# A change to a kernel

A Trainium2 kernel in raw Bass. Each change is traced through the code before it is run; then its result is given, and at the end why.

## The inputs

From the reference program:

~~~python
D_MODEL = 1024
BATCH = 1
SEQ = 256
DEPTH = 1
NORM_EPS = 1e-5
ATT_HEAD_DIM = 128
ATT_HEADS_PER_GROUP = 4
DILATED_GROUPS = ((128, 1), (512, 4), (2048, 16))
N_ATT_GROUPS = len(DILATED_GROUPS)
N_ATT_HEADS = N_ATT_GROUPS * ATT_HEADS_PER_GROUP
ATT_OUT_WIDTH = ATT_HEADS_PER_GROUP * ATT_HEAD_DIM
REL_BUCKETS = 32
REL_MAX_DIST = 2048
RET_HEADS = 4
RET_DK = 128
RET_DV = 256
RET_CHUNK = 128
ROPE_BASE = 10000.0
PROJ_SPLITS = (
    N_ATT_HEADS * ATT_HEAD_DIM, N_ATT_HEADS * ATT_HEAD_DIM, N_ATT_HEADS * ATT_HEAD_DIM,
    RET_HEADS * RET_DK, RET_HEADS * RET_DK,
    RET_HEADS * RET_DV, RET_HEADS * RET_DV,
    D_MODEL, D_MODEL,
)
PROJ_WIDTH = sum(PROJ_SPLITS)
PROJ_OFFSETS = tuple(int(v) for v in np.cumsum(PROJ_SPLITS)[:-1])
N_EXPERTS = 32
TOP_K = 4
D_EXPERT = 1024
SWIGLU_LIMIT = 7.0
SWIGLU_ALPHA = 1.702
MOE_BLOCK = 256
kernel_name = "hybrid_dilated_retention_moe_block"
_drawn_inputs = setup_inputs
def setup_inputs(seed: int = 0) -> dict:
    key = jax.random.key(seed)
    ks = jax.random.split(key, 16)
    D = D_MODEL
    nrm = jax.random.normal
    ret_w = RET_HEADS * RET_DV
    return {
        "x": nrm(ks[0], (BATCH, SEQ, D), jnp.float32),
        "norm_mix_g": 1.0 + 0.02 * nrm(ks[1], (DEPTH, D), jnp.float32),
        "w_in": nrm(ks[2], (DEPTH, D, PROJ_WIDTH), jnp.float32) * D ** -0.5,
        "rel_bias": 0.5 * nrm(ks[3], (REL_BUCKETS, N_ATT_HEADS), jnp.float32),
        "w_att_branch": nrm(ks[4], (DEPTH, ATT_OUT_WIDTH, D), jnp.float32) * ATT_OUT_WIDTH ** -0.5,
        "w_ret_branch": nrm(ks[5], (DEPTH, ret_w, D), jnp.float32) * ret_w ** -0.5,
        "w_out": nrm(ks[6], (DEPTH, D, D), jnp.float32) * D ** -0.5,
        "norm_ffn_g": 1.0 + 0.02 * nrm(ks[7], (DEPTH, D), jnp.float32),
        "w_router": nrm(ks[8], (DEPTH, D, N_EXPERTS), jnp.float32) * D ** -0.5,
        "b_router": 0.01 * nrm(ks[9], (DEPTH, N_EXPERTS), jnp.float32),
        "w1": nrm(ks[10], (DEPTH, N_EXPERTS, D, 2 * D_EXPERT), jnp.float32) * D ** -0.5,
        "b1": 0.01 * nrm(ks[11], (DEPTH, N_EXPERTS, 2 * D_EXPERT), jnp.float32),
        "w2": nrm(ks[12], (DEPTH, N_EXPERTS, D_EXPERT, D), jnp.float32) * D_EXPERT ** -0.5,
        "b2": 0.01 * nrm(ks[13], (DEPTH, N_EXPERTS, D), jnp.float32),
        "norm_final_g": 1.0 + 0.02 * nrm(ks[14], (D,), jnp.float32),
    }
def setup_inputs(seed=0):
    import zlib
    import numpy as np
    out = dict(_drawn_inputs(seed))
    spreads = {}
    factors = {'b1': 8.0, 'b2': 8.0, 'norm_final_g': 2.874}
    for name, (base, spread) in spreads.items():
        noise = np.random.default_rng([zlib.crc32(name.encode()), seed]).standard_normal(out[name].shape)
        drawn = base * np.exp(spread * noise) if base else spread * noise
        out[name] = jnp.asarray(drawn.astype(out[name].dtype))
    for name, factor in factors.items():
        out[name] = (out[name] * factor).astype(out[name].dtype)
    return out
~~~

## The kernel

This version passes the check below. Parts that the changes do not touch are left out, as marked.

~~~python
from contextlib import ExitStack
import numpy as np
import concourse.bass as bass
from concourse import mybir
ALU = mybir.AluOpType
ACT = mybir.ActivationFunctionType
AX = mybir.AxisListType
F32 = mybir.dt.float32
F32R = mybir.dt.float32r
BF16 = mybir.dt.bfloat16
I32 = mybir.dt.int32
U32 = mybir.dt.uint32
P = 128
D = 1024
T = 256
KC = D // P
TT = T // P
EPS = 1e-5
HALF = 512
SLOTS = 4
GROUPS = 3
N_ATT_HEADS = SLOTS * GROUPS
WINDOWS = ((128, 1), (512, 4), (2048, 16))
ATT_SCALE = 128.0 ** -0.5
REL_BUCKETS, REL_MAX_DIST = 32, 2048
MASKED = -1.0e30
RH = 4
DV = 256
N_EXP = 32
TOP_K = 4
F = 1024
CAP = 64
FQ = F // P
LIMIT = 7.0
ALPHA = 1.702
MAX_EXTRA = 16
W1_UNITS = 4
W1_ROWS = KC // W1_UNITS
# ... lines 39 to 44 stand in the diff
N_UNITS = N_EXP * E_UNITS
BIAS_ROWS = 3 * N_EXP
GROUP_COLS = [0, 512, 1024, 1536, 2048, 2560, 4608, 5120,
              3072, 3584, 4096, 5632, 6144, 6656, 7168,
              7680, 8192, 8704, 9216]
N_GROUPS = len(GROUP_COLS)
QK_GROUPS = 8
W_BUFS = 2
UNITS = 4
LAST_UNIT = N_GROUPS * UNITS
BRANCH_UNITS = 12
LAST_BRANCH = LAST_UNIT + BRANCH_UNITS
BRANCH_DONE = [LAST_UNIT + 2, LAST_UNIT + 6, LAST_UNIT + 8, LAST_UNIT + 12]
def host_constants():
    f = np.float32
    p = np.arange(P)
    t = np.arange(T)
    ident = np.eye(P, dtype=f)
    inv = (f(10000.0) ** (-np.arange(0, P, 2, dtype=f) / f(P))).astype(f)
    ang = (t.astype(f)[:, None] * inv[None]).astype(f)
    cos = np.repeat(np.cos(ang).T, 2, axis=0).astype(f)
# ... lines 66 to 70 left out
    before = (p[:, None] < p[None, :]).astype(f)
# ... lines 72 to 88 left out
    return {"c_early": early, "c_lasting": lasting, "c_decay": decay, "c_onehot": onehot,
            "c_mask": mask, "c_item": item, "c_expert": e_of}
def hybrid_block_kernel(nc, x_in, g_mix, w_in, rel_bias, w_att, w_ret, w_out, g_ffn, w_router, b_router,
                        w1, b1, w2, b2, g_final, c_early, c_lasting, c_decay, c_onehot, c_mask, c_item,
                        c_expert, out):
    with ExitStack() as ctx:
        def sb(name, shape, dt=F32):
            return ctx.enter_context(nc.sbuf_tensor(name, shape, dt))
        def sem(name):
            return ctx.enter_context(nc.semaphore(name))
        ps = ctx.enter_context(nc.psum_tensor("ps", [P, 8, HALF], F32))
        psf = ps[:, :, :].rearrange("p b n -> p (b n)")
        def bank(b, n=1):
            return psf[:, b * HALF:(b + n) * HALF]
        w1_ring = sb("w1_ring", [P, KC, 2 * F])
        w1_ring_end = nc.sbuf_base
        w2_ring = sb("w2_ring", [P, FQ, D])
        w1_flat = w1_ring[:, :, :].rearrange("p k n -> p (k n)")
        w2_flat = w2_ring[:, :, :].rearrange("p k n -> p (k n)")
        win = [w1_flat[:, b * KC * HALF:(b + 1) * KC * HALF].rearrange("p (k n) -> p k n", k=KC)
               for b in range(W_BUFS)]
        w_parts = nc.alloc_sbuf_tensor_at("w_parts", [P, UNITS, 2, 2, HALF], F32R, offset=w1_ring_end - 4 * UNITS * 4 * HALF)
        A_QK = sb("A_QK", [P, 8192 + 2048])
# ... lines 112 to 117 stand in the diff
        mergedT_hi = nc.alloc_sbuf_tensor_at("mergedT_hi", [P, KC, T], F32R, offset=nc.sbuf_base - 4 * 2304)
        x_parts = nc.alloc_sbuf_tensor_at("x_parts", [P, 3 * TT, D], BF16, offset=nc.sbuf_base - 4 * 2304)
        gr = sb("gr", [P, TT, D])
        mergedT_lo = nc.alloc_sbuf_tensor_at("mergedT_lo", [P, KC, T], F32R, offset=nc.sbuf_base - 4 * TT * D)
        attT_hi = sb("attT_hi", [P, SLOTS, T], F32R)
        xb = sb("xb", [P, TT, D])
        hT_apart = (nc.sbuf_base - 4 * TT * D - hT_at) // 4
        hT_both = nc.alloc_sbuf_tensor_at("hT_both", [P, hT_apart + KC * T], F32R, offset=hT_at)
        hT_hi = hT_both[:, 0:KC * T].rearrange("p (k t) -> p k t", k=KC)
        hT_lo = hT_both[:, hT_apart:hT_apart + KC * T].rearrange("p (k t) -> p k t", k=KC)
        behind_xb = nc.alloc_sbuf_tensor_at("behind_xb", [P, UNIT_WORDS], F32, offset=nc.sbuf_base - 4 * UNIT_WORDS)
        gain = sb("gain", [P, D])
        attT_lo = nc.alloc_sbuf_tensor_at("attT_lo", [P, SLOTS, T], F32R, offset=nc.sbuf_base - 4 * D)
        lasting = sb("lasting", [P, 5 * P])
        before_bf = sb("before_bf", [P, P], BF16)
        ones_bf = sb("ones_bf", [P, P], BF16)
        wr_sb = sb("wr_sb", [P, KC, N_EXP])
        br_sb = sb("br_sb", [P, N_EXP])
        item_sb = sb("item_sb", [1, P])
        expert_sb = sb("expert_sb", [P, N_EXP])
        g_col = sb("g_col", [P, KC])
# ... lines 139 to 144 left out
        qk = A_QK[:, 0:8192].rearrange("p (g c t) -> p g c t", g=QK_GROUPS, c=4)
        early = A_QK[:, 8192:8192 + 2 * T]
        cosT, sinT = early[:, 0:T], early[:, T:2 * T]
        xn = A_QK[:, 4096:6144].rearrange("p (t n) -> p t n", t=TT)
        gateA = A_QK[:, 0:2048].rearrange("p (t n) -> p t n", t=TT)
        gateR = A_QK[:, 2048:4096].rearrange("p (t n) -> p t n", t=TT)
        watt = A_QK[:, 6144:10240].rearrange("p (c n) -> p c n", c=4)
# ... lines 152 to 157 left out
        tab_sb = w2_flat[0:N_ATT_HEADS, 7168:7552]
        ptb = A_PT[:, 0:2304].rearrange("p (b g q) -> p b g q", b=2, g=GROUPS)
        toep = w2_flat[:, 0:3072].rearrange("p (h c) -> p h c", h=N_ATT_HEADS)
        decay = w2_flat[:, 3072:4096].rearrange("p (h i) -> p h i", h=RH)
        probs = w2_flat[:, 4096:6400].rearrange("p (b g k) -> p b g k", b=2, g=GROUPS)
        st = w2_flat[:, 6400:7936].rearrange("p (h i) -> p h i", h=RH)
        swapped = [w2_flat[:, 6400 - 1152 * i:7424 - 1152 * i] for i in range(2)]
        merged = gr[:, :, :].rearrange("p a n -> p (a n)").rearrange("p (h t n) -> p h t n", h=2, t=TT)
        wret = w2_flat.rearrange("p (k n) -> p k n", k=KC)
        xT = [A_W[:, 5120 - 1024 * t:6144 - 1024 * t].rearrange("p (k q) -> p k q", k=KC) for t in range(TT)]
        squares = A_W[:, 0:2048].rearrange("p (t d) -> p t d", t=TT)
        junk = w2_flat[:, 0:D]
# ... lines 170 to 201 left out
        bias_f = w2_flat[0:BIAS_ROWS, 4096:7168]
# ... lines 203 to 232 left out
        s_small = sem("router_loaded")
# ... lines 234 to 236 left out
        s_win = [[sem(f"w_in_loaded{b}_{half}") for half in range(2)] for b in range(W_BUFS)]
        s_wh = sem("w_in_high_parts")
        s_wl = sem("w_in_low_parts")
# ... lines 240 to 307 left out
        s_xte1 = sem("second_tile_x_transposed_stored")
        s_lo = sem("residual_low_parts")
        s_bf = sem("bf16_tables_ready")
        class Steps:
            def __init__(self, name):
                self.w1_used = sem(f"{name}_w1_used")
                self.w2_used = sem(f"{name}_w2_used")
                self.sel1 = sem(f"{name}_first_bias_row_chosen")
                self.sel2 = sem(f"{name}_second_bias_row_chosen")
                self.slots = sem(f"{name}_slots_ready")
                self.wslots = sem(f"{name}_gated_slots_ready")
                self.gathered = sem(f"{name}_scales_then_tokens_gathered")
                self.scales = sem(f"{name}_scales_ready")
                self.x = sem(f"{name}_x_stored")
                self.g = sem(f"{name}_gate_clamped")
                self.sig = sem(f"{name}_sigmoid_done")
                self.act = sem(f"{name}_act_ready")
                self.at = sem(f"{name}_act_transposed")
                self.ate = sem(f"{name}_act_transposed_stored")
                self.ye = sem(f"{name}_y_stored")
                self.sw = sem(f"{name}_scatter_transposed")
# ... lines 329 to 337 stand in the diff
        s_extra2 = [sem(f"extra_w2_loaded{u}") for u in range(W2_UNITS)]
        def w1_part(n):
# ... lines 340 to 354 stand in the diff
        HALF_UNITS = 3
        OUT_DONE = LAST_BRANCH + KC - 1
        def w1_number(e, u):
            return u if e == 0 else W1_UNITS + E_UNITS * (e - 1) + u
# ... lines 359 to 372 stand in the diff
            return rows_of(view)[:, :, ::-1]
# ... lines 374 to 382 stand in the diff
        def unit_views(u):
            raw = win[u // UNITS % W_BUFS][:, 2 * (u % UNITS):2 * (u % UNITS) + 2, :]
            return raw, w_parts[:, u % UNITS, 0], w_parts[:, u % UNITS, 1]
        def branch_views(r):
            h, n = divmod(r, UNITS + 2)
            cols = slice(h * HALF, (h + 1) * HALF)
            raw = watt[:, 2 * n:2 * n + 2, cols] if n < 2 else wret[:, 2 * n - 4:2 * n - 2, cols]
            return raw, w_parts[:, r % UNITS, 0], w_parts[:, r % UNITS, 1]
        def wout_views(k):
            parts = w_parts[:, k if k < UNITS else k % 2, :, :, :].rearrange("p m a n -> p m (a n)")
            return wout[:, k, :], parts[:, 0], parts[:, 1]
        block = ctx.enter_context(nc.Block())
        @block.sync
        def _(sp):
            for t in range(TT):
                sp.dma_start(xb[:, t, :], x_in[t * P:(t + 1) * P, :]).then_inc(s_x[t], 16)
            for u in range(UNITS):
                rows = slice(2 * u * P, 2 * (u + 1) * P)
                sp.dma_start(win[0][:, 2 * u:2 * u + 2, :],
                             w_in[rows, GROUP_COLS[0]:GROUP_COLS[0] + HALF].rearrange("(k p) n -> p k n", p=P))\
                    .then_inc(s_quarter[u], 16)
            def load_win(g):
                if g >= W_BUFS:
                    sp.wait_ge(s_wl, UNITS * (g - W_BUFS + 1))
# ... lines 407 to 410 left out
            for g in range(1, 17):
# ... lines 412 to 418 left out
                if g in (9, 10):
                    sp.wait_ge(s_bias, 12)
                    sp.wait_ge(s_tab, 16)
                    sp.wait_ge(s_qk, g - 2)
                    raw = A_QK[:, (g - 3) * 1024:(g - 2) * 1024]
                    for odd in range(2):
                        sp.dma_start(swapped[g - 9][odd::2, :], raw[1 - odd::2, :]).then_inc(s_rotm, 16)
                if g == 2:
                    for part in range(3):
                        rows = slice(part * N_EXP, (part + 1) * N_EXP)
                        sp.dma_start(bias_f[rows, 0:2 * F], b1).then_inc(s_bload, 16)
                        sp.dma_start(bias_f[rows, 2 * F:2 * F + D], b2).then_inc(s_bload, 16)
            sp.wait_ge(s_rs, RH)
            sp.dma_start(watt, w_att.rearrange("(k p) n -> p k n", p=P)).then_inc(s_watt, 16)
            load_win(17)
            sp.wait_ge(s_ro, TT)
            for half in range(2):
                sp.dma_start(wret[:, 4 * half:4 * half + 4, :],
                             w_ret[half * HALF:(half + 1) * HALF, :].rearrange("(k p) n -> p k n", p=P))\
                    .then_inc(s_wret, 16)
# ... lines 439 to 447 stand in the diff
            sp.dma_start(wout[:, 5:8, :], w_out[5 * P:D, :].rearrange("(k p) n -> p k n", p=P)).then_inc(s_woutb, 16)
            sp.wait_ge(s_wl, LAST_BRANCH)
            load_w1(sp, 0, 2, 2)
            load_w1(sp, 0, 3, 3)
            sp.wait_ge(s_wu, LAST_BRANCH)
            load_w1(sp, 1, 0, 4)
            load_w1(sp, 1, 1, 5)
# ... lines 455 to 502 stand in the diff
            n = sp.value_load(list_i[0:1, 0:1], min_val=0, max_val=MAX_EXTRA)
            with sp.If(n > 0):
                with sp.Fori(0, n) as i:
                    sp.wait_ge(s_scattered, i + N_EXP + 1)
                    e = sp.value_load(list_i[0:1, bass.ds(i + 32, 1)], min_val=0, max_val=N_EXP - 1)
                    for u in range(W1_UNITS):
                        sp.dma_start(w1_tile(w1_part(u)), w1_source(e, u)).then_inc(s_extra1[u], 16)
                    for u in range(W2_UNITS):
                        sp.dma_start(w2_tile(w2_part(u)), w2_source(e, u)).then_inc(s_extra2[u], 16)
            for n, (t, h, cols) in enumerate(HALVES):
                sp.wait_ge(s_fin, n + 1)
                sp.dma_start(out[t * P:(t + 1) * P, cols], xb[:, t, cols]).then_inc(s_out, 16)
            sp.wait_ge(s_out, 16 * 2 * TT)
        @block.gpsimd
        def _(pool):
            pool.memset(ones_bf[:, :], 1.0).then_inc(s_const, 1)
            pool.memset(warm, 1.0).then_inc(s_const, 1)
            pool.memset(eps_col, EPS).then_inc(s_const, 1)
            pool.wait_ge(s_last, 16)
            pool.tensor_copy(before_bf[:, :], lasting[:, P:2 * P]).then_inc(s_bf, 1)
            pool.wait_ge(s_bload, 96)
            for c in range(3):
# ... lines 525 to 528 left out
                for part in (1, 2):
                    rows = slice(part * N_EXP, (part + 1) * N_EXP)
                    pool.wait_ge(s_bias, 4 * c + part)
                    pool.tensor_tensor(bias_f[rows, cols], bias_f[rows, cols], bias[rows, cols], ALU.subtract)\
                        .then_inc(s_rest_b, 1)
                    pool.wait_ge(s_rest_b, 3 * c + part)
                    pool.tensor_copy(bias[rows, cols], bias_f[rows, cols]).then_inc(s_bias, 1)
                rows = slice(2 * N_EXP, 3 * N_EXP)
                pool.wait_ge(s_bias, 4 * c + 3)
                pool.tensor_tensor(bias_f[rows, cols], bias_f[rows, cols], bias[rows, cols], ALU.subtract)\
                    .then_inc(s_rest_b, 1)
                pool.wait_ge(s_rest_b, 3 * c + 3)
                pool.tensor_copy(bias[rows, cols], bias_f[rows, cols]).then_inc(s_bias, 1)
# ... lines 542 to 570 left out
        def _(act):
            def store_projection(g):
                b = 2 * (g % 2)
                act.wait_ge(s_wu, UNITS * (g + 1))
                if g == 0:
                    act.activation(turned(A_QK[:, 0:1024]), rows_of(bank(b, 2)), ACT.Copy).then_inc(s_qk, 1)
# ... lines 577 to 587 left out
                else:
                    to = (gateA, gateR)[(g - 15) // 2][:, :, (g - 15) % 2 * HALF:((g - 15) % 2 + 1) * HALF]
                    act.activation(to, ps[:, b:b + 2, :], ACT.Sigmoid).then_inc(s_proje, 1)
            def high(u):
                raw, hi, _ = unit_views(u)
# ... lines 593 to 616 left out
                act.wait_ge(s_ht, b + 1)
                act.wait_ge(s_gcol, 1)
                for c in range(2 * b, 2 * b + 2):
                    last = act.activation(hT_hi[:, c, :], ps[:, 4 + b, (c % 2) * T:(c % 2 + 1) * T], ACT.Copy,
                                          scale=gmix_col[:, c:c + 1])
                last.then_inc(s_hte, 1)
            raw, hi, _ = unit_views(0)
            act.wait_ge(s_quarter[0], 16)
            act.activation(hi[:, 0, :], raw[:, 0, :], ACT.Copy).then_inc(s_w0, 1)
            act.wait_ge(s_ht, 1)
            act.wait_ge(s_gcol, 1)
            act.activation(hT_hi[:, 0, :], ps[:, 4, 0:T], ACT.Copy, scale=gmix_col[:, 0:1]).then_inc(s_w0, 1)
            act.activation(hi[:, 1, :], raw[:, 1, :], ACT.Copy).then_inc(s_wh, 1)
            act.activation(hT_hi[:, 1, :], ps[:, 4, T:2 * T], ACT.Copy, scale=gmix_col[:, 1:2]).then_inc(s_hte, 1)
            act.wait_ge(s_h, 1)
            act.activation(xn[:, 1, HALF:D], xb[:, 1, HALF:D], ACT.Copy, scale=rstd[:, 1:2]).then_inc(s_ha, 1)
            high(1)
            high_tokens(1)
            high(2)
            high_tokens(2)
            high(3)
# ... lines 638 to 651 stand in the diff
            store_and_split(2)
            act.wait_ge(s_tab, 16)
            act.dma_start(toep, bass.AP(scratch.tensor, 0, [[1, P], [384, N_ATT_HEADS], [1, T]])).then_inc(s_toep, 16)
            for g in range(3, 5):
                store_and_split(g)
            def exps(s):
                act.wait_ge(s_max, s + 1)
                act.activation(probs[:, s % 2, :, 0:P], probs[:, s % 2, :, 0:P], ACT.Exp,
                               bias=negmax[:, 2 * s:2 * s + 1], accum_out=denom[:, 2 * s:2 * s + 1]).then_inc(s_exp, 1)
                act.activation(probs[:, s % 2, :, P:384], probs[:, s % 2, :, P:384], ACT.Exp,
                               bias=negmax[:, 2 * s + 1:2 * s + 2],
                               accum_out=denom[:, 2 * s + 1:2 * s + 2]).then_inc(s_exp, 1)
            def store_pt(s):
                for g in range(GROUPS):
                    act.wait_ge(s_pt, GROUPS * s + g + 1)
                    if s >= 2:
                        act.wait_ge(s_pv, s - 1)
                    act.activation(ptb[:, s % 2, g, :], ps[:, 4 + g, 0:384], ACT.Copy).then_inc(s_pte, 1)
            for g in range(5, 10):
                store_and_split(g)
            exps(0)
# ... lines 673 to 690 left out
            def high_branch(r):
                raw, hi, _ = branch_views(r)
                act.wait_ge(*((s_watt, 16) if r % (UNITS + 2) < 2 else (s_wret, 32)))
                act.wait_ge(s_wu, LAST_UNIT + r - UNITS + 1)
                act.activation(hi, raw, ACT.Copy).then_inc(s_wh, 1)
            def high_out(k):
                raw, hi, _ = wout_views(k)
# ... lines 698 to 712 left out
            act.dma_start(gain[:, :], bass.AP(g_final.tensor, 0, [[0, P], [1, D]])).then_inc(s_gain, 16)
# ... lines 714 to 758 left out
            def store_act(s, i):
                act.wait_ge(s.at, i + 1)
# ... lines 761 to 771 left out
            act.wait_ge(main.at, N_EXP)
# ... lines 773 to 789 left out
        def _(pe):
# ... lines 791 to 797 left out
            def keep_busy(count):
                for _ in range(count):
# ... lines 800 to 816 left out
            def tokens_both(k):
                row = hT_both[:, k * T:(k + 1) * T]
                return bass.AP(row.tensor, row.offset, [row.ap[0], [hT_apart, 2], [1, T]])
            def project(g, behind_first_row=None):
# ... lines 821 to 827 left out
                for u in range(UNITS):
                    pe.wait_ge(s_wl, UNITS * g + u + 1)
                    for kk in range(2):
                        k = 2 * u + kk
                        first, last = k == 0, k == KC - 1
                        hi, lo = w_parts[:, u, 0, kk, :], w_parts[:, u, 1, kk, :]
                        if g < 8:
                            for c in range(4):
                                o = ps[:, 2 * b + c, :].rearrange("p (a t) -> p a t", a=2)
                                wh, wl = hi[:, c * P:(c + 1) * P], lo[:, c * P:(c + 1) * P]
                                pe.matmul(o, wh, tokens_both(k), start=first, stop=False, skip_group_check=True)
                                mm = pe.matmul(o[:, 0, :], wl, hT_hi[:, k, :], start=False, stop=last,
                                               skip_group_check=True)
                        else:
                            for t in range(TT):
                                hh, hl = hT_hi[:, k, t * P:(t + 1) * P], hT_lo[:, k, t * P:(t + 1) * P]
                                pe.matmul(bank(b + t), hh, hi, start=first, stop=False)
# ... lines 845 to 849 left out
            def project_first():
                def products(u, w, tokens, opens, closes, rows=range(2)):
                    for kk in rows:
# ... lines 853 to 859 left out
                for u in range(UNITS):
# ... lines 861 to 872 left out
                    pe.wait_ge(s_wl, u + 1)
# ... lines 874 to 951 left out
            def branch_unit(r, first_bank, hi_of, lo_of, k0, n_k):
                pe.wait_ge(s_wl, LAST_UNIT + r + 1)
# ... lines 954 to 987 left out
            def add_out(k, t, half):
                mh, ml = mergedT_hi[:, k, t * P:(t + 1) * P], mergedT_lo[:, k, t * P:(t + 1) * P]
                _, wh, wl = wout_views(k)
# ... lines 991 to 1002 left out
            def logits(t, ks):
                for k in ks:
                    rows = wr_sb[:, k, :].rearrange("p (a e) -> p a e", a=1).broadcast_to([P, 4, N_EXP])
                    mm = pe.matmul(ps[:, t, 0:P].rearrange("p (a e) -> p a e", a=4), xT[t][:, k, :], rows,
                                   start=(k == 0), stop=(k == KC - 1))
                return mm
            def fill(b, count):
                for _ in range(count):
                    pe.matmul(ps[:, b, P:2 * P], ones_bf[:, :], ones_bf[:, :], start=True, stop=True)
            for k in range(KC - 1):
                pe.wait_ge(s_ml, k // 2 + 1)
                pe.wait_ge(s_wl, LAST_BRANCH + k + 1)
# ... lines 1015 to 1024 left out
            pe.wait_ge(s_wl, LAST_BRANCH + KC)
# ... lines 1026 to 1074 left out
            def gather_first():
                pe.wait_ge(main.slots, 1)
                for part, (ready, count) in enumerate(((s_hi, 2 * TT), (s_mid, 2), (s_lo, 2))):
                    pe.wait_ge(ready, count)
# ... lines 1079 to 1086 left out
                        scales.then_inc(main.gathered, 1)
                mm.then_inc(main.gathered, 1)
            def hidden_unit(flat, u, row_done=None):
                tile = w1_tile(flat)
                for j in range(W1_ROWS):
                    k = u * W1_ROWS + j
                    for c in range(4):
                        o = ps[CAP * (c % 2):CAP * (c % 2) + CAP, c // 2, :]
                        mm = pe.matmul(o, XT[:, k, :], tile[:, j, c * HALF:(c + 1) * HALF],
                                       start=(k == 0), stop=(k == KC - 1))
                    if j == 0 and row_done is not None:
                        mm.then_inc(row_done, 1)
                return mm
            def hidden_bias(s, i):
                pe.wait_ge(s.sel1, i + 1)
                for c in range(4):
                    o = ps[CAP * (c % 2):CAP * (c % 2) + CAP, c // 2, :]
                    pe.matmul(o, sel1[0:BIAS_ROWS, :], bias[:, c * HALF:(c + 1) * HALF], start=False, stop=False)
            def hidden(i, first, rounds=0, row_done=None, behind_unit=None):
                if row_done is None:
                    pe.wait_ge(main.x, i + 1)
# ... lines 1108 to 1115 stand in the diff
                    if u == (0 if row_done is None else 2):
                        hidden_bias(main, i)
                    if behind_unit is not None and u == behind_unit[0]:
                        behind_unit[1]()
            def hidden_extra(i):
                pe.wait_ge(extra.x, i + 1)
                for u in range(W1_UNITS):
                    pe.wait_ge(s_extra1[u], i * 16 + 16)
                    hidden_unit(w1_part(u), u).then_inc(extra.w1_used, 1)
                    if u == 0:
                        hidden_bias(extra, i)
            def transpose_act(s, i):
                pe.wait_ge(s.act, i + 1)
                for j in range(4):
                    mm = pe.transpose(ps[:, 2, j * P:(j + 1) * P], act_sb[:, j * P:(j + 1) * P], ident)
                mm.then_inc(s.at, 1)
            def transpose_slots(s, i):
                pe.wait_ge(s.wslots, i + 1)
                for t in range(TT):
                    mm = pe.transpose(ps[:, 2, t * P:(t + 1) * P], s_w[:, t, :], ident)
                mm.then_inc(s.sw, 1)
            def down_bias(s, i):
                pe.wait_ge(s.sel2, i + 1)
                pe.wait_ge(s.ate, i + 1)
                for c in range(2):
                    pe.matmul(ps[CAP * c:CAP * c + CAP, 3, :], sel2[0:BIAS_ROWS, :],
                              bias[:, 2 * F + c * HALF:2 * F + (c + 1) * HALF], start=True, stop=False)
            def down_row(flat, q):
                for c in range(2):
                    lhs = actT[:, (q % 4) * P + (q // 4) * CAP:(q % 4) * P + (q // 4) * CAP + CAP]
                    mm = pe.matmul(ps[CAP * c:CAP * c + CAP, 3, :], lhs,
                                   w2_tile(flat)[:, q % W2_ROWS, c * HALF:(c + 1) * HALF],
                                   start=False, stop=(q == FQ - 1))
                return mm
            def down_unit(flat, u):
                for q in range(u * W2_ROWS, (u + 1) * W2_ROWS):
                    mm = down_row(flat, q)
                return mm
# ... lines 1154 to 1168 stand in the diff
                        hidden_bias(main, N_EXP - 1)
                        pe.wait_ge(main.swe, N_EXP - 1)
                        transpose_act(main, N_EXP - 2)
                        pe.wait_ge(main.ye, N_EXP - 1)
                        scatter_tile(0, sc_w, y_sb)
# ... lines 1174 to 1185 stand in the diff
            def last_row(flat, q):
                for c in range(2):
                    lhs = last_actT[:, (q % 4) * P + (q // 4) * CAP:(q % 4) * P + (q // 4) * CAP + CAP]
                    mm = pe.matmul(ps[CAP * c:CAP * c + CAP, 1, :], lhs,
                                   w2_tile(flat)[:, q % W2_ROWS, c * HALF:(c + 1) * HALF],
                                   start=False, stop=(q == FQ - 1))
                return mm
            def down_last():
                i = N_EXP - 1
                down_bias(main, i - 1)
                down_halves(0, i - 1, 0, down_row)
                transpose_slots(main, i - 1)
                pe.wait_ge(main.act, i + 1)
                for j in range(4):
                    mm = pe.transpose(ps[:, 0, j * P:(j + 1) * P], act_sb[:, j * P:(j + 1) * P], ident)
                mm.then_inc(main.at, 1)
                down_halves(1, i - 1, 1, down_row)
                pe.wait_ge(main.swe, i + 1)
                transpose_slots(main, i)
                pe.wait_ge(main.sel2, i + 1)
                pe.wait_ge(main.ate, i + 1)
                for c in range(2):
# ... lines 1208 to 1214 stand in the diff
                mm.then_inc(s_used, 1)
            def project_down_extra(i):
                down_bias(extra, i)
                for u in range(W2_UNITS):
                    pe.wait_ge(s_extra2[u], i * 16 + 16)
                    down_unit(w2_part(u), u).then_inc(extra.w2_used, 1)
                    if u == 0:
                        transpose_slots(extra, i)
            def scatter_tile(t, weights, y):
                for c in range(2):
                    rows = slice(CAP * c, CAP * c + CAP)
                    mm = pe.matmul(bank(4 + 2 * t + c), weights[rows, t * P:(t + 1) * P], y[rows, :], start=False,
                                   stop=True, skip_group_check=True)
                return mm
            def scatter(s, i):
                pe.wait_ge(s.ye, i + 1)
                pe.wait_ge(s.swe, i + 1)
                for t in range(TT):
                    mm = scatter_tile(t, sc_w, y_sb)
                mm.then_inc(s_scattered, 1)
            def scatter_last():
# ... lines 1236 to 1247 left out
            hidden(0, w1_number(0, 0), row_done=s_wu, behind_unit=(2, second_scales))
# ... lines 1249 to 1253 left out
            with pe.Fori(0, (N_EXP - 2) // TURN) as r:
                rounds = r * (16 * TURN * E_UNITS // RING)
                for k in range(TURN):
                    i = r * TURN + k
# ... lines 1258 to 1260 left out
                    hidden(i + 1, w1_number(k + 1, 0), rounds, behind_unit=(0, transpose_previous))
# ... lines 1262 to 1266 left out
                    project_down(i, w2_number(k, 0), rounds)
# ... lines 1268 to 1280 left out
        def _(dve):
# ... lines 1282 to 1289 left out
            def low(u):
                raw, hi, lo = unit_views(u)
                dve.wait_ge(s_wh, u + 1)
                dve.tensor_tensor(lo, raw, hi.bitcast(F32), ALU.subtract).then_inc(s_wl, 1)
# ... lines 1294 to 1296 left out
            def low_tokens(b):
                dve.wait_ge(s_hte, b + 1)
                for c in range(2 * b, 2 * b + 2):
                    last = dve.scalar_tensor_tensor(hT_lo[:, c, :], ps[:, 4 + b, (c % 2) * T:(c % 2 + 1) * T],
# ... lines 1301 to 1411 left out
            for t in range(TT):
# ... lines 1413 to 1417 left out
                for h in range(RH):
                    n = 4 * t + h
                    last = dve.scalar_tensor_tensor(gr[:, t, h * DV:(h + 1) * DV], ret_head(t, h), mv[:, n, 0:1],
# ... lines 1421 to 1424 left out
            for u in range(17 * UNITS + 2, LAST_UNIT):
                low(u)
            dve.wait_ge(s_small, 80)
            for k in range(KC):
                dve.tensor_scalar(wr_sb[:, k, :], wr_sb[:, k, :], g_col[:, k:k + 1], None, ALU.mult).then_inc(s_wr, 1)
            def low_branch(r):
                raw, hi, lo = branch_views(r)
                dve.wait_ge(s_wh, LAST_UNIT + r + 1)
                dve.tensor_tensor(lo, raw, hi.bitcast(F32), ALU.subtract).then_inc(s_wl, 1)
            def low_out(k):
                raw, hi, lo = wout_views(k)
                dve.wait_ge(s_wh, LAST_BRANCH + k + 1)
                dve.tensor_tensor(lo, raw, hi.bitcast(F32), ALU.subtract).then_inc(s_wl, 1)
# ... lines 1438 to 1522 left out
            def slots(s, i, col):
                for t in range(TT):
                    last = dve.tensor_scalar(s_one[:, t, :], slot_ids[:, 0:CAP], posm[:, t, bass.ds(col, 1)], None,
                                             ALU.is_equal)
                last.then_inc(s.slots, 1)
            def choose_bias(tile, done, col):
                dve.tensor_scalar(tile[0:BIAS_ROWS, :], lasting[0:BIAS_ROWS, 2 * P:2 * P + CAP],
                                  own[0:BIAS_ROWS, bass.ds(col, 1)], None, ALU.mult).then_inc(done, 1)
            gain_of_row = g_col[:, :].rearrange("p (k a) -> p k a", a=1).broadcast_to([P, KC, CAP])
            def store_scales(s, i, scale):
                dve.wait_ge(s.gathered, i * 2 + 1)
                rows = ps[:, 3, 0:CAP].rearrange("p (a s) -> p a s", a=1).broadcast_to([P, KC, CAP])
                dve.tensor_tensor(scale, rows, gain_of_row, ALU.mult).then_inc(s.scales, 1)
# ... lines 1536 to 1542 left out
            for n, rows in enumerate((slice(0, W1_ROWS), slice(W1_ROWS, KC))):
                count = rows.stop - rows.start
                scaled = dve.tensor_tensor(first_scale[:, rows, :], scale_row.broadcast_to([P, count, CAP]),
                                           gain_of_row[:, rows, :], ALU.mult)
# ... lines 1547 to 1552 left out
                dve.tensor_tensor(XT[:, rows, :], bank(2).rearrange("p (k s) -> p k s", k=KC)[:, rows, :],
                                  first_scale[:, rows, :], ALU.mult).then_inc(main.x if n else s_xfirst, 1)
# ... lines 1555 to 1594 left out
            def gated_slots(s, i, col):
                for t in range(TT):
                    last = dve.tensor_scalar(s_w[:, t, :], slot_ids, posm[:, t, bass.ds(col, 1)],
                                             gates[:, t, bass.ds(col, 1)], ALU.is_equal, ALU.mult)
                last.then_inc(s.wslots, 1)
            def hidden_done(i):
                dve.wait_ge(s_used, i * E_UNITS + 2 * W1_UNITS - E_UNITS)
            def down_done(i):
                dve.wait_ge(s_used, i * E_UNITS + W1_UNITS + E_UNITS)
# ... lines 1604 to 1627 left out
            dve.wait_ge(s_used, W1_UNITS)
# ... lines 1629 to 1651 left out
            dve.wait_ge(s_used, N_UNITS)
            dve.tensor_copy(last_y, bank(1)).then_inc(main.ye, 1)
            n = dve.value_load(list_i[0:1, 0:1], min_val=0, max_val=MAX_EXTRA)
            with dve.If(n > 0):
# ... lines 1656 to 1658 left out
                with dve.Fori(0, n) as i:
                    item = dve.value_load(list_i[0:1, bass.ds(i + 16, 1)], min_val=0, max_val=P - 1)
# ... lines 1661 to 1666 left out
                    dve.wait_ge(extra.w1_used, i * W1_UNITS + W1_UNITS)
                    activate(extra, i)
                    store_scatter(extra, i)
                    dve.wait_ge(extra.w2_used, i * W2_UNITS + W2_UNITS)
# ... lines 1671 to 1680 left out
_INS = ["x", "norm_mix_g", "w_in", "rel_bias", "w_att_branch", "w_ret_branch", "w_out", "norm_ffn_g",
        "w_router", "b_router", "w1", "b1", "w2", "b2", "norm_final_g"]
# ... lines 1683 to 1703 left out
~~~

## The check

Each version is built for the chip and then run in the instruction-level simulator with its race detector on. The run must end, and the outputs must be finite and agree with the reference within bounds. A version can fail by a data race, a semaphore race, a deadlock, NaN or inf, wrong values, a read of memory that it has not written, or a refusal by the build. The simulator fills memory that was never written with NaN and refuses most reads of bytes that still belong to an earlier tile. The race detector takes semaphore waits and drains, with what follows from them, as order. Queue order serves between TensorE's matmuls and transposes, except in the row-tile case below; on another engine it does not order a compute instruction's write after an earlier compute instruction's read, whatever the distance. It also counts as data races, when nothing orders them, two engines on one PSUM bank and 32-partition quadrant, reads included; two matmuls from different row tiles of one tiling mode into one bank and quadrant; and two Pool instructions in which different Q7 cores both read or both write the same 16 partitions, the cores being counted from each operand's start partition. A wait on an engine's compute instruction covers its earlier compute instructions. Most reads of SBUF or PSUM bytes last written under another tensor's name are refused, padding included.

## Change 1, to the kernel above

~~~diff
--- before.py
+++ after.py
@@ -39,6 +39,7 @@
 W2_UNITS = 2
 W2_ROWS = FQ // W2_UNITS
 E_UNITS = W1_UNITS + W2_UNITS
+PAIR_ROWS = 2 * W1_ROWS
 UNIT_WORDS = W1_ROWS * 2 * F
 RING = 10
 TURN = 5
@@ -112,6 +113,7 @@
         retT_hi = nc.alloc_sbuf_tensor_at("retT_hi", [P, KC, T], F32R, offset=nc.sbuf_base - 4 * 10240 + 4 * 4096)
         behind_watt = nc.alloc_sbuf_tensor_at("behind_watt", [P, UNIT_WORDS], F32, offset=nc.sbuf_base - 4 * 2048)
         retT_lo = sb("retT_lo", [P, KC, T], F32R)
+        two_behind_qk = nc.alloc_sbuf_tensor_at("two_behind_qk", [P, 2 * UNIT_WORDS], F32, offset=nc.sbuf_base - 4 * 2 * UNIT_WORDS)
         A_W = sb("A_W", [P, 8192])
         hT_at = nc.sbuf_base - 4 * 8192 + 4 * 5120
         A_PT = sb("A_PT", [P, 2304])
@@ -329,9 +331,10 @@
                 self.swe = sem(f"{name}_scatter_stored")
                 self.chain = sem(f"{name}_vector_steps")
         main, extra = Steps("main"), Steps("extra")
-        s_w2half = [sem(f"last_w2_second_half_loaded{n}") for n in range(3)]
+        s_w2half = [sem(f"late_half_unit_loaded{n}") for n in range(6)]
         s_first = sem("first_tile_scattered")
-        s_unit = [sem(f"ring_unit_loaded{j}") for j in range(RING)]
+        s_pair = [sem(f"ring_pair_loaded{j}") for j in range(RING // 2)]
+        s_odd = sem("ring_unit_loaded_behind_xb")
         s_used = sem("ring_units_used")
         s_xfirst = sem("first_rows_of_first_tokens_stored")
         s_extra1 = [sem(f"extra_w1_loaded{u}") for u in range(W1_UNITS)]
@@ -340,15 +343,20 @@
             return w1_flat[:, n * UNIT_WORDS:(n + 1) * UNIT_WORDS]
         def w2_part(n):
             return w2_flat[:, n * UNIT_WORDS:(n + 1) * UNIT_WORDS]
-        ring = [w1_part(1), w1_part(0), w2_part(0), w2_part(1), A_QK[:, UNIT_WORDS:2 * UNIT_WORDS], behind_watt[:, :],
-                A_QK[:, 0:UNIT_WORDS], w1_part(3), w1_part(2), behind_xb[:, :]]
+        ring = [w1_part(0), w1_part(1), w2_part(0), w2_part(1), A_QK[:, UNIT_WORDS:2 * UNIT_WORDS], behind_watt[:, :],
+                A_QK[:, 0:UNIT_WORDS], behind_xb[:, :], w1_part(2), w1_part(3)]
+        ring_pair = {0: w1_flat[:, 0:2 * UNIT_WORDS], 2: w2_flat[:, 0:2 * UNIT_WORDS], 4: two_behind_qk[:, :],
+                     8: w1_flat[:, 2 * UNIT_WORDS:4 * UNIT_WORDS]}
+        FIRST_PAIR = 26
         def w1_tile(flat):
             return flat.rearrange("p (j n) -> p j n", j=W1_ROWS)
         def w2_tile(flat):
             return flat.rearrange("p (j n) -> p j n", j=W2_ROWS)
         def w1_source(e, u):
-            rows = W1_ROWS * P
-            return w1[bass.ds(e, 1), u * rows:(u + 1) * rows, :].rearrange("e (p j) n -> p (e j) n", j=W1_ROWS)
+            return w1_both(e, u)[:, u % 2 * W1_ROWS:(u % 2 + 1) * W1_ROWS, :]
+        def w1_both(e, u):
+            rows = PAIR_ROWS * P
+            return w1[bass.ds(e, 1), u // 2 * rows:(u // 2 + 1) * rows, :].rearrange("e (p j) n -> p (e j) n", j=PAIR_ROWS)
         def w2_source(e, u):
             rows = W2_ROWS * P
             return w2[bass.ds(e, 1), u * rows:(u + 1) * rows, :].rearrange("e (p j) n -> p (e j) n", j=W2_ROWS)
@@ -359,14 +367,37 @@
         def w2_number(e, u):
             return W1_UNITS + E_UNITS * e + W1_UNITS + u if e < N_EXP - 1 else N_UNITS - W2_UNITS + u
         def place(n):
-            in_halves = n >= RING and n % RING < HALF_UNITS
-            return ring[n % RING], s_unit[n % RING], 16 * (n // RING + 1 + in_halves)
+            at = n % RING
+            if at == RING - 3:
+                return ring[at], s_odd, 16 * (n // RING + 1), 1
+            if at == RING - 4:
+                return ring[at], s_pair[at // 2], 16 * (n // RING + 1), 1
+            halves = (2, 1, 0, 0, 0)[at // 2] if n >= RING else 0
+            return ring[at], s_pair[at // 2], 32 * (n // RING + 1) + 16 * halves, 2
         def load_w1(sp, e, u, n):
-            flat, landed, _ = place(n)
+            flat, landed, _, _ = place(n)
             sp.dma_start(w1_tile(flat), w1_source(e, u)).then_inc(landed, 16)
         def load_w2(sp, e, u, n):
-            flat, landed, _ = place(n)
+            flat, landed, _, _ = place(n)
             sp.dma_start(w2_tile(flat), w2_source(e, u)).then_inc(landed, 16)
+        def load_expert_w1(sp, e, i, used):
+            for u in range(0, W1_UNITS, 2):
+                n = w1_number(i, u)
+                if n >= FIRST_PAIR and n % RING in ring_pair:
+                    to, source = ring_pair[n % RING].rearrange("p (j n) -> p j n", j=PAIR_ROWS), w1_both(e, u)
+                    sp.wait_ge(s_used, used + n + 1 - RING + 1)
+                    for odd in range(2):
+                        sp.dma_start(to[odd::2], source[odd::2]).then_inc(s_pair[n % RING // 2], 16)
+                    continue
+                for one in range(2):
+                    if n + one >= RING + HALF_UNITS:
+                        sp.wait_ge(s_used, used + n + one - RING + 1)
+                        load_w1(sp, e, u + one, n + one)
+        def load_expert_w2(sp, e, i, used):
+            n = w2_number(i, 0)
+            for u in range(W2_UNITS):
+                sp.wait_ge(s_used, used + n + u - RING + 1)
+                load_w2(sp, e, u, n + u)
         def rows_of(view):
             return view.rearrange("p (b q) -> p b q", q=P)
         def turned(view):
@@ -374,9 +405,9 @@
         def query_key_rows(g):
             return A_QK[:, g * 1024:(g + 1) * 1024].rearrange("p (c a q) -> p c a q", c=4, q=P)
         def by_unit_row(view):
-            return view.rearrange("q (u p j) -> q u j p", p=P, j=W1_ROWS)
+            return view.rearrange("q (u p j) -> q u j p", p=P, j=PAIR_ROWS)
         def in_unit_rows(view):
-            return view.rearrange("q (u j p) -> q u j p", p=P, j=W1_ROWS)
+            return view.rearrange("q (u j p) -> q u j p", p=P, j=PAIR_ROWS)
         def x_part(part, t):
             return x_parts[:, (0, 1, 2, 4, 5, 3)[2 * part + t], :]
         HALVES = [(t, h, slice(h * HALF, (h + 1) * HALF)) for t in range(TT) for h in range(2)]
@@ -439,9 +470,9 @@
             load_win(18)
             sp.dma_start(wout[:, 0:5, :], w_out[0:5 * P, :].rearrange("(k p) n -> p k n", p=P)).then_inc(s_wouta, 16)
             sp.wait_ge(s_wl, UNITS * 18)
+            load_w1(sp, 0, 1, 1)
+            sp.wait_ge(s_wl, LAST_UNIT)
             load_w1(sp, 0, 0, 0)
-            sp.wait_ge(s_wl, LAST_UNIT)
-            load_w1(sp, 0, 1, 1)
             sp.wait_ge(s_wu, LAST_UNIT)
             for t in range(TT):
                 sp.dma_start(xb[:, t, :], x_in[t * P:(t + 1) * P, :]).then_inc(s_x[t], 16)
@@ -455,48 +486,33 @@
             sp.wait_ge(s_mg, 2)
             load_w1(sp, 1, 2, 6)
             sp.wait_ge(s_wu, LAST_BRANCH + UNITS)
-            load_w1(sp, 1, 3, 7)
+            load_w2(sp, 0, 1, 9)
             sp.wait_ge(s_wo, 3)
             load_w2(sp, 0, 0, 8)
             sp.wait_ge(s_x2, 2 * TT)
-            load_w2(sp, 0, 1, 9)
+            load_w1(sp, 1, 3, 7)
             for u in range(HALF_UNITS):
                 sp.wait_ge(s_wu, OUT_DONE + u + 1)
-                sp.dma_start(w1_tile(ring[u])[:, 0, :], w1_source(2, u)[:, 0, :]).then_inc(s_unit[u], 16)
+                sp.dma_start(w1_tile(ring[u])[:, 0, :], w1_source(2, u)[:, 0, :]).then_inc(s_pair[u // 2], 16)
                 sp.wait_ge(s_used, u + 1)
-                sp.dma_start(w1_tile(ring[u])[:, 1, :], w1_source(2, u)[:, 1, :]).then_inc(s_unit[u], 16)
+                sp.dma_start(w1_tile(ring[u])[:, 1, :], w1_source(2, u)[:, 1, :]).then_inc(s_pair[u // 2], 16)
             for i in range(1, TURN):
-                for u in range(HALF_UNITS if i == 1 else 0, W1_UNITS):
-                    n = w1_number(i + 1, u)
-                    sp.wait_ge(s_used, n - RING + 1)
-                    load_w1(sp, i + 1, u, n)
-                for u in range(W2_UNITS):
-                    n = w2_number(i, u)
-                    sp.wait_ge(s_used, n - RING + 1)
-                    load_w2(sp, i, u, n)
+                load_expert_w1(sp, i + 1, i + 1, 0)
+                load_expert_w2(sp, i, i, 0)
             with sp.Fori(1, (N_EXP - 2) // TURN) as r:
                 for i in range(TURN):
-                    for u in range(W1_UNITS):
-                        n = w1_number(i + 1, u)
-                        sp.wait_ge(s_used, r * (TURN * E_UNITS) + n - RING + 1)
-                        load_w1(sp, r * TURN + i + 1, u, n)
-                    for u in range(W2_UNITS):
-                        n = w2_number(i, u)
-                        sp.wait_ge(s_used, r * (TURN * E_UNITS) + n - RING + 1)
-                        load_w2(sp, r * TURN + i, u, n)
-            for u in range(W1_UNITS):
-                n = w1_number(N_EXP - 1, u)
-                sp.wait_ge(s_used, n - RING + 1)
-                load_w1(sp, N_EXP - 1, u, n)
+                    load_expert_w1(sp, r * TURN + i + 1, TURN + i + 1, (r - 1) * (TURN * E_UNITS))
+                    load_expert_w2(sp, r * TURN + i, TURN + i, (r - 1) * (TURN * E_UNITS))
+            load_expert_w1(sp, N_EXP - 1, N_EXP - 1, 0)
             for n, (e, u) in enumerate(((N_EXP - 2, 0), (N_EXP - 2, 1), (N_EXP - 1, 0))):
                 sp.wait_ge(s_used, w2_number(e, u) - RING + 1)
-                flat, landed, _ = place(w2_number(e, u))
+                flat = ring[w2_number(e, u) % RING]
                 for h in range(2):
                     rows = slice(h * W2_ROWS // 2, (h + 1) * W2_ROWS // 2)
-                    sp.dma_start(w2_tile(flat)[:, rows, :], w2_source(e, u)[:, rows, :]).then_inc(s_w2half[n] if h else landed, 16)
+                    sp.dma_start(w2_tile(flat)[:, rows, :], w2_source(e, u)[:, rows, :]).then_inc(s_w2half[2 * n + h], 16)
             sp.wait_ge(s_used, N_UNITS - 1 - RING + 1)
             for j in range(W2_ROWS):
-                flat, _, _ = place(N_UNITS - 1)
+                flat = ring[(N_UNITS - 1) % RING]
                 sp.dma_start(w2_tile(flat)[:, j, :], w2_source(N_EXP - 1, 1)[:, j, :]).then_inc(s_quarter[j], 16)
             sp.wait_ge(s_used, N_UNITS)
             sp.wait_ge(s_table, 1)
@@ -638,14 +654,14 @@
             high_tokens(3)
             store_and_split(0)
             act.dma_start(decay, c_decay.rearrange("p (h i) -> p h i", h=RH)).then_inc(s_decay, 16)
-            act.dma_start(wr_sb[:, :, :].rearrange("p (u j) e -> p u j e", j=W1_ROWS),
-                          w_router.rearrange("(u p j) e -> p u j e", p=P, j=W1_ROWS)).then_inc(s_small, 16)
+            act.dma_start(wr_sb[:, :, :].rearrange("p (u j) e -> p u j e", j=PAIR_ROWS),
+                          w_router.rearrange("(u p j) e -> p u j e", p=P, j=PAIR_ROWS)).then_inc(s_small, 16)
             act.dma_start(br_sb[:, :], bass.AP(b_router.tensor, 0, [[0, P], [1, N_EXP]])).then_inc(s_small, 16)
             act.dma_start(item_sb[:, :], c_item).then_inc(s_small, 16)
             act.dma_start(expert_sb[:, :], c_expert).then_inc(s_small, 16)
             with nc.allow_non_contiguous_dma(reason="1024 words, off the critical path"):
-                act.dma_start(g_col[:, :].rearrange("p (u j) -> p u j", j=W1_ROWS),
-                              g_ffn.rearrange("(u p j) -> p u j", p=P, j=W1_ROWS)).then_inc(s_small, 16)
+                act.dma_start(g_col[:, :].rearrange("p (u j) -> p u j", j=PAIR_ROWS),
+                              g_ffn.rearrange("(u p j) -> p u j", p=P, j=PAIR_ROWS)).then_inc(s_small, 16)
             store_and_split(1)
             act.wait_ge(s_tabd, 1)
             act.dma_start(scratch, tab_sb).then_inc(s_tab, 16)
@@ -1108,8 +1124,8 @@
                 else:
                     pe.wait_ge(s_xfirst, 1)
                 for u in range(W1_UNITS):
-                    flat, landed, count = place(first + u)
-                    pe.wait_ge(landed, rounds + count)
+                    flat, landed, count, loads = place(first + u)
+                    pe.wait_ge(landed, loads * rounds + count)
                     if u == 1 and row_done is not None:
                         pe.wait_ge(main.x, i + 1)
                     hidden_unit(flat, u, row_done if u < HALF_UNITS else None).then_inc(s_used, 1)
@@ -1154,15 +1170,15 @@
             def project_down(i, first, rounds=0):
                 down_bias(main, i)
                 for u in range(W2_UNITS):
-                    flat, landed, count = place(first + u)
-                    pe.wait_ge(landed, rounds + count)
+                    flat, landed, count, loads = place(first + u)
+                    pe.wait_ge(landed, loads * rounds + count)
                     down_unit(flat, u).then_inc(s_used, 1)
                     if u == 0:
                         transpose_slots(main, i)
             def hidden_last():
                 pe.wait_ge(main.x, N_EXP)
                 for u in range(W1_UNITS):
-                    flat, landed, count = place(w1_number(N_EXP - 1, u))
+                    flat, landed, count, _ = place(w1_number(N_EXP - 1, u))
                     pe.wait_ge(landed, count)
                     hidden_unit(flat, u).then_inc(s_used, 1)
                     if u == 0:
@@ -1174,12 +1190,12 @@
                     if u == 1:
                         scatter_tile(1, sc_w, y_sb).then_inc(s_scattered, 1)
             def down_halves(n, e, u, row):
-                flat, landed, count = place(w2_number(e, u))
+                flat = ring[w2_number(e, u) % RING]
                 for h in range(2):
                     if n == 2 and h == 1:
                         pe.wait_ge(main.ye, N_EXP)
                         scatter_tile(1, sc_w, y_sb).then_inc(s_scattered, 1)
-                    pe.wait_ge(*((s_w2half[n], 16) if h else (landed, count)))
+                    pe.wait_ge(s_w2half[2 * n + h], 16)
                     for j in range(h * W2_ROWS // 2, (h + 1) * W2_ROWS // 2):
                         mm = row(flat, u * W2_ROWS + j)
                 mm.then_inc(s_used, 1)
@@ -1208,7 +1224,7 @@
                     pe.matmul(ps[CAP * c:CAP * c + CAP, 1, :], sel2[0:BIAS_ROWS, :],
                               bias[:, 2 * F + c * HALF:2 * F + (c + 1) * HALF], start=True, stop=False)
                 down_halves(2, i, 0, last_row)
-                flat, _, _ = place(w2_number(i, 1))
+                flat = ring[w2_number(i, 1) % RING]
                 for j in range(W2_ROWS):
                     pe.wait_ge(s_quarter[j], 32)
                     mm = last_row(flat, W2_ROWS + j)
~~~

### Trace

1. Hunks in order.
 - `PAIR_ROWS = 4` is added.
 - A new SBUF name `two_behind_qk` covers 8192 words ending at `retT_lo`'s end.
 - `s_w2half` grows to 6; `s_unit[10]` becomes `s_pair[5]` plus `s_odd`.
 - `ring` is reordered, and `ring_pair` and `FIRST_PAIR = 26` are added. The w1 row layout becomes p*4+j over 512 rows.
 - `place` returns four values; `load_expert_w1` and `load_expert_w2` are new.
 - `by_unit_row` and `in_unit_rows` take four rows.
 - The sync queue's prologue is reordered, and its loops and tail are rewritten.
 - The `wr_sb` and `g_col` loads take the new layout.
 - The TensorE waits in `hidden`, `project_down`, `hidden_last` and `down_halves` follow the new counts.

2. Addresses of the new tensor. UNIT_WORDS = 2*2*1024 = 4096. `A_QK` has 10240 words and `retT_lo` 2048, ending at word 12288 from `A_QK`'s start. `two_behind_qk` starts at 12288-8192 = 4096. `ring[4]` is `A_QK[:, 4096:8192]`. `behind_watt` is placed 2048 words before `A_QK`'s end, thus 8192 to 12288. The pair covers exactly `ring[4]` and `ring[5]`, and nothing of `A_W`. The addresses agree; the three names differ, which step 8 takes up.

3. Row layout. Does each weight row meet its token row? Unit u row j has k = 2u+j. The source row is (u//2)*512 + 4p + 2*(u%2) + j, and k = 4*(u//2) + 2*(u%2) + j. `w_router` and `g_ffn` are loaded as u*512 + 4p + j with the same k, and both view helpers use `j=PAIR_ROWS`. For u=3, j=1, p=0, k=7 the source row is 512+3 on both sides. It agrees.

4. Counts in the first rounds. `s_pair[0]` gets 16 from n=1 and 16 from n=0; the waits for both are 32. Units 10 and 11 come in two halves each, adding 64, so 96; `place(10)` gives 32*2 + 16*2 = 96. `s_pair[1]`: 32 for units 2 and 3, 32 for unit 12 and 16 for unit 13 make 80; `place(12)` gives 64+16 = 80. Position 6 uses `s_pair[3]` and position 7 uses `s_odd`, 16 per round. Could an early half of unit 10 satisfy a wait for unit 1? It is issued after unit 0's first row, and that row ran only after the value 32, when both units had landed. A single load of unit 14 likewise starts after `s_used` 5, past the wait on pair 4/5. That suspicion falls.

5. Counts in a middle trip. With r=1, k=0, `first=4` and `rounds` = 16*30/10 = 48. The wait is 2*48+32 = 128 for real units 34 and 35. Rounds 0 to 3 of positions 4 and 5 deliver 4*32 = 128. Position 6 waits 48+16 = 64 for unit 36, its fourth load. Both hold. The last w1 unit 184 waits 32*19 = 608, the sum of 19 rounds of two loads.

6. Deadlock through the pair loads. Unit pair 28/29 waits for 28+1-10+1 = 20 uses, so unit 19 is done and both slots are free. The consumption order is hidden(i+1), then down(i), matching the number order. Loads lie about eight units ahead, and each waits only for uses of earlier units, so the load that TensorE waits for can always be issued. The prologue stores 9 after `LAST_BRANCH + UNITS`, 8 after `s_wo` 3 and 7 after `s_x2`; these keep the old addresses' waits (`w1_part(3)`, `w1_part(2)`, `behind_xb`). The swap of units 0 and 1 likewise keeps each address's old wait. No cycle appears.

7. Tail. `s_w2half[2*n + h]` for n 0..2 uses indices 0..5, each 16 once. DMAs with `to[odd::2]` write 64 partitions in steps of two through dim 0, and two DMAs give 32. Increments on one semaphore by two DMAs in flight are here waited for only as the full sum. This closes by count.

8. Names. Which bytes are written under which name before each read? `load_expert_w1` for expert i writes `ring_pair[n % RING]` when n >= 26 and the position is in the table. Expert 4 has n=22 and 24, both below 26, so `load_w1` writes `ring[4]` and `ring[5]` under `A_QK` and `behind_watt`. Expert 5 has n=28 and 30, positions 8 and 0, whose pair views are views of `w1_flat`, the same name as `w1_part`. Expert 6 has n=34, position 4: the DMA writes `two_behind_qk`, all 8192 words.

9. The reader of unit 34. `hidden` takes `flat, landed, count, loads = place(first + u)`, and `place` returns `ring[at]`, here `A_QK[:, UNIT_WORDS:2 * UNIT_WORDS]`. `hidden_unit` reads `tile = w1_tile(flat)` as the moving operand. No reader names `two_behind_qk`: the only printed uses are its allocation and `ring_pair`. Unit 35 is read as `behind_watt`. Is there a later write under the old names between? The next use of these slots is unit 44, which needs unit 34's use first. So TensorE reads, as `A_QK`, bytes last written as `two_behind_qk`. The check refuses such a read, even though values and waits are right. Position 2 (n=52, for example) uses `w2_flat`, whose name matches, so only position 4 is affected.

10. Is it reached on every schedule? Expert 6 is loaded in the sync queue's `Fori` at r=1, i=0 with number `w1_number(6, 0)` = 34, and all experts run unconditionally. Ordering is by the 128 wait, so the refused read always comes.

11. Weighing: layout, counts, slot reuse and deadlock close. The one fault is the read of `A_QK` bytes written under the new alias, certain at expert 6's first units. The forecast is a refused read of another tensor's bytes.

Verdict before the run: it reads memory that it has not written, or goes out of bounds (chance of passing: 8 in 100).

### Result

The version read memory that it had not written, or went out of bounds.

~~~text
RuntimeError: Attempt to read data for sbuf tensor A_QK (id: 9) accessed memory that's potentially conflicting with
  - two_behind_qk_52 (line 116, 
~~~

## Trying a fix

Step 9 found this fault: the message's `A_QK` (id: 9) is the name in `ring[4]`, and `two_behind_qk_52` the one the pair load wrote, its line cut off after 116. `ring[5]` has the same slip as `behind_watt`; both entries need the pair's name.

~~~diff
--- before.py
+++ after.py
@@ -344,5 +344,5 @@
         def w2_part(n):
             return w2_flat[:, n * UNIT_WORDS:(n + 1) * UNIT_WORDS]
-        ring = [w1_part(0), w1_part(1), w2_part(0), w2_part(1), A_QK[:, UNIT_WORDS:2 * UNIT_WORDS], behind_watt[:, :],
+        ring = [w1_part(0), w1_part(1), w2_part(0), w2_part(1), two_behind_qk[:, 0:UNIT_WORDS], two_behind_qk[:, UNIT_WORDS:],
                 A_QK[:, 0:UNIT_WORDS], behind_xb[:, :], w1_part(2), w1_part(3)]
         ring_pair = {0: w1_flat[:, 0:2 * UNIT_WORDS], 2: w2_flat[:, 0:2 * UNIT_WORDS], 4: two_behind_qk[:, :],
~~~

Units 4, 5, 14, 15, 24, 25 and the pair from 34 on are now written and read as `two_behind_qk`, so one loop instruction serves every trip. Addresses, counts and waits stay. `A_QK[:, 0:UNIT_WORDS]` remains a separate half that no pair covers. The risk is a left-out reader that still uses an old name after unit 4 is loaded, or a later fault that the refusal hid; neither looks likely. Chance of passing: 88 in 100.

The patched version passed the check.

The run confirms that the name clash was the only fault the check met. The patched version was not run on a chip. By the code, addresses, counts, waits and order stay as they were, so the patch only quiets the check: the program moves and reads the same bytes as before it. It gives up no overlap and no part of the change. No printed line reads `behind_watt` any more. "a separate half" is wrong: `A_QK[:, 0:UNIT_WORDS]` is 4096 of 10240 words.

## Why change 1 failed

The rule comes from the check: most reads of bytes last written under another tensor's name, this matmul operand's among them, are refused, whatever the addresses and waits. Before the change, the ring's loads and reads both took their view from `ring[n % RING]`, so each slot had one name. By the code, the pair DMAs fill the very bytes read, and the wait for 128 on `s_pair[2]` covers all their increments. Only the checker objects.

The trace in hindsight. The verdict was right, by the real cause. Step 9 decided it, with step 8's count giving unit 34 as the first pair load at position 4.

Step 9 is false in "so only position 4 is affected": the same DMAs also write position 5, which is read as `behind_watt`, so unit 35 breaks the rule too. Step 11 is too narrow for the same reason in "The one fault is the read of `A_QK` bytes".

Step 5 is false in "The last w1 unit 184": `w1_number(31, 0)` = 184 is the first w1 unit of the last expert. The last is 187, at position 7 on `s_odd`, waiting for 16*19 = 304. The 608 for unit 184 is right.

Step 3 rests partly on left-out uses of the two view helpers. The patched version keeps the same layout, counts, pair loads and prologue order, so its pass settles those doubts for the check.

To carry over. When a change writes bytes under a new, overlapping SBUF name, check for each later read that the last write to its bytes used the name that the read uses, on every trip of a loop, even where addresses and semaphore counts agree.
